# A change to a kernel

A Trainium2 kernel in raw Bass. Each change is traced through the code before it is run; then its result is given, and at the end why.

## The inputs

From the reference program:

~~~python
D_MODEL = 1024
BATCH = 1
SEQ = 1024
DEPTH = 1
HEAD_DIM = 64
D_A = D_MODEL // 4
D_B = 3 * D_MODEL // 8
D_C = 3 * D_MODEL // 8
D_MIX = D_A + D_B + D_C
N_HEADS_A = D_A // HEAD_DIM
N_BLOCKS_B = D_B // HEAD_DIM
N_HEADS_C = D_C // HEAD_DIM
CHUNK = 128
CONV_B = 4
LRU_C = 8.0
LORA_W = 64
LORA_A = 64
LORA_G = 128
D_FF = 2816
CONV_FF = 3
N_MOD = 6
EPS = 1e-6
LN_EPS = 1e-5
GN_EPS = 64e-5
P_A = 2 * D_A
P_B = 2 * D_B
P_C = 3 * D_C + LORA_W + LORA_A + LORA_G
P_IN = P_A + P_B + P_C
_first_inputs = first_inputs
_narrow_inputs = first_inputs
CHUNK_2 = 64
D_MIX_2 = D_MODEL
S5_WIDTH = D_MIX_2 // 2
S5_GROUP = 16
S5_GROUPS = S5_WIDTH // S5_GROUP
S5_STATE = 64
S5_DT_MIN = 0.001
S5_DT_MAX = 0.1
RET_WIDTH = D_MIX_2 - S5_WIDTH
RET_HEADS = 4
RET_DV = RET_WIDTH // RET_HEADS
RET_DK = RET_DV // 2
D_IN = S5_WIDTH + 2 * RET_HEADS * RET_DK + 2 * RET_WIDTH
CONV_W = 3
ROPE_BASE = 10000.0
DEEPNORM_ALPHA = (2.0 * DEPTH) ** 0.25
DEEPNORM_BETA = (8.0 * DEPTH) ** -0.25
def setup_inputs(seed=0):
    out = dict(first_inputs(seed))
    for name, value in second_inputs(seed + 1).items():
        if name != "x":
            out[name + "_2"] = value
    return out
def setup_inputs(seed=0):
    import zlib
    import numpy as np
    out = dict(_drawn_inputs(seed))
    spreads = {}
    factors = {'rwkv_k_k': 2.694, 's5_lambda_re_2': 3.237, 's5_glu_b_2': 8.0, 's5_out_gain_2': 4.303}
    for name, (base, spread) in spreads.items():
        noise = np.random.default_rng([zlib.crc32(name.encode()), seed]).standard_normal(out[name].shape)
        drawn = base * np.exp(spread * noise) if base else spread * noise
        out[name] = __import__('jax').numpy.asarray(drawn.astype(out[name].dtype))
    for name, factor in factors.items():
        out[name] = (out[name] * factor).astype(out[name].dtype)
    return out
~~~

## The kernel

This version passes the check below. Parts that the changes do not touch are left out, as marked.

~~~python
from contextlib import ExitStack
import numpy as np
import concourse.bass as bass
from concourse import mybir
F32 = mybir.dt.float32
BF16 = mybir.dt.bfloat16
F32R = mybir.dt.float32r
I32 = mybir.dt.int32
ALU = mybir.AluOpType
ACT = mybir.ActivationFunctionType
P = 128
D = 1024
S = 1024
# ... lines 14 to 17 left out
EPS = 1e-6
LN_EPS = 1e-5
# ... lines 20 to 40 left out
NVEC = _at
# ... lines 42 to 49 left out
NCONST = _at
# ... lines 51 to 54 left out
        at, n = CONST[name]
# ... lines 56 to 84 left out
    half = 32
# ... lines 86 to 91 left out
def build(nc, a):
    with ExitStack() as ctx:
        sems, counts = {}, {}
        def E(name):
            if name not in sems:
                sems[name] = ctx.enter_context(nc.semaphore(name))
            return sems[name]
        def sb(name, shape, dt=F32):
            return ctx.enter_context(nc.sbuf_tensor(name, shape, dt))
        with nc.sbuf_tensor("work", [P, 47, S], F32) as W:
# ... lines 102 to 109 left out
        par = sb("par", [P, NVEC])
        cst = sb("cst", [P, NCONST])
        sm = sb("small", [P, 320])
# ... lines 113 to 119 left out
        def w(slot):
            if slot >= 48:
                return EX[:, slot - 48, :]
            return W[:, slot, :] if slot < 47 else slot_47[:, :]
        def col(name, i=0, n=1):
            return par[:, COL[name] + i:COL[name] + i + n]
        def const(name):
            at, n = CONST[name]
            return cst[:, at:at + n]
        def small(at, n=1):
            return sm[:, at:at + n]
        def bank(b):
            return PT[b // 2][:, (b % 2) * 512:(b % 2) * 512 + 512]
        MOD, G1, G2, OMM, CLRU, NCLRU, OMKA, EPSC, PMID, PEND, STAT = 0, 48, 56, 64, 76, 80, 84, 88, 92, 116, 140
        RS, KKS, GNS = 220, 232, 248
        X, H = 0, 8
        U, V, T, XR, G, LRU2 = 16, 0, 2, 5, 18, 32
        RR, KK, VV, XWA, XG = 21, 24, 27, 30, 31
        Z, B, GG, BV = 0, 3, (6, 7, 32), (33, 34, 37)
        T1, T2, T3, T4 = 47, 48, 49, 50
        CB, MODRING = 33, 21
        WRAW, HLO = 35, 38
        CA, CB_, CC, CD = (8, 9, 10), (11, 12, 13), (14, 15, 38), (39, 40, 41)
# ... lines 143 to 146 left out
        plan, place, ordinal = [], {}, {}
        n_by = {"act": 0, "dve": 0}
        def use(name, eng):
            n_by[eng] += 1
            place[name] = len(plan)
            ordinal[name] = n_by[eng]
# ... lines 153 to 164 stand in the diff
            use(f"c{j}", "dve")
        BESIDE = (("c1", "c4", "c7"), ("c2", "c5", "c8"), ("o0", "o1", "o2"))
        for i in range(3):
            first, second, third = BESIDE[i]
# ... lines 169 to 184 left out
        for nm in ("ss2", "rb2", "ssf", "rbf"):
# ... lines 186 to 199 left out
        NJOBS2 = len(JOBS2)
        job2 = {nm: n for n, (nm, _) in enumerate(JOBS2)}
        for item in ORDER2:
# ... lines 203 to 209 left out
            else:
                for nm, eng in S5_STEPS[item[0]]:
                    use(f"{nm}{item[1]}", eng)
        for nm, eng in [("sc0", "dve"), ("kt0", "act"), ("sc1", "dve"), ("kt1", "act"), ("sc2", "dve"), ("sc3", "dve"),
# ... lines 214 to 228 stand in the diff
            counts[name] = counts.get(name, 0) + 1
            ins.then_inc(E(name), 1)
            eng.wait_ge(E(name), counts[name])
            return counts[name]
        def filled(eng, name):
            eng.wait_ge(E("pt_filled"), place[name] + 1)
        def emptied(eng, ins, name, who):
            did(eng, ins, f"pt_emptied_{who}")
        def claim(pe, name):
            at = place[name] - 4
# ... lines 239 to 245 stand in the diff
        def p1_raw(n):
            return M27[:, WRAW - 27 + n % 2, :]
        def p1_hi(n):
            return WR[:, n % 3, :]
        def p1_lo(n):
            return M45[:, :, :].rearrange("p a n -> p (a n)").bitcast(BF16)[:, (n % 3) * S:(n % 3) * S + S]
        def hi(slot):
            return HR[:, slot - H, :]
        def top_half(ap):
            return ap.bitcast(BF16)[:, 1::2]
        def lo(slot, i):
            return w(slot + i // 2).bitcast(BF16)[:, (i % 2) * S:(i % 2) * S + S]
        def token_sums(pe, name, src, rhs, n):
            claim(pe, name)
# ... lines 260 to 265 stand in the diff
            pe.wait_ge(E(ready[0]), ready[1])
            for st in range(8):
                ins = pe.matmul(pt(name)[:, st * P:(st + 1) * P], rows(st), const("ident"), start=True, stop=True,
                                skip_group_check=True)
            ins.then_inc(E("pt_filled"), 1)
        def one_row(st):
            return small(RS + st).to_broadcast([P, P])
        def head_rows(pe, name, ready, at):
            claim(pe, name)
            pe.wait_ge(E(ready[0]), ready[1])
            for st in range(8):
                for h in range(2):
                    ins = pe.matmul(pt(name)[h * HD:(h + 1) * HD, st * P:(st + 1) * P],
                                    small(at + 2 * st + h).to_broadcast([P, HD]), const("ident"), start=True, stop=True,
                                    skip_group_check=True)
# ... lines 281 to 284 left out
        def stats_matmuls(pe, name, src, n, weights, ready, per=1):
# ... lines 286 to 294 left out
        def linear(pe, name, weights, rhs_slots, wait=None, ready=None):
# ... lines 296 to 380 left out
            def V_(ins, name="dve_step"):
                return did(dve, ins, name)
# ... lines 383 to 588 left out
        def rstd_act(act, n):
            act.wait_ge(E("rstd_recip"), n)
            did(act, act.activation(small(RS, 8), small(RS, 8), ACT.Sqrt), "rstd_sqrt")
        def rstd_dve(dve, name, scale, eps):
            filled(dve, name)
            did(dve, dve.tensor_scalar(small(RS, 8), pt(name)[:, 0:8], scale, eps, ALU.mult, ALU.add), "pt_emptied_dve")
            did(dve, dve.reciprocal(small(RS, 8), small(RS, 8)), "rstd_recip")
# ... lines 596 to 611 left out
        def after_core_dve(dve):
            def V_(ins, name="dve_step"):
                return did(dve, ins, name)
# ... lines 615 to 617 left out
                V_(dve.tensor_tensor(w(Z + i), w(Z + i), pt(f"gm{i}")[:, :], ALU.subtract), "pt_emptied_dve")
# ... lines 619 to 642 left out
            for k in range(9):
# ... lines 644 to 646 left out
                if k > 0:
                    dve.wait_ge(E("rhs_hi"), 8 + k)
                    V_(dve.scalar_tensor_tensor(lo(HLO, k - 1), w(SQ2[k - 1]), small(MOD + 24 + k - 1),
                                                hi(H + k - 1).bitcast(F32),
                                                ALU.add, ALU.subtract), "rhs_split")
# ... lines 652 to 669 stand in the diff
            return HR[:, k, :] if t == 0 else HR0[:, k, :]
# ... lines 671 to 674 left out
        FH = FT // 2
        WCOLS = FH * P
# ... lines 677 to 679 left out
        def w_hi(n, cols):
            return WR[:, :, :].rearrange("p a n -> p (a n)")[:, (n % 2) * WCOLS:(n % 2) * WCOLS + cols]
        def w_lo(n, cols):
            flat = M45[:, :, :].rearrange("p a n -> p (a n)").bitcast(BF16)
            return flat[:, (n % 2) * WCOLS:(n % 2) * WCOLS + cols]
        def hidden_lo(j):
            return M27[:, j // 2, :].bitcast(BF16)[:, (j % 2) * S:(j % 2) * S + S]
        JOBS = 2 * (2 * FH + 8)
# ... lines 688 to 717 left out
        def ffn_pt(t, n):
            return PT[(FFN_PT[t] + n) % 4]
        def pt_released(at):
            t, half, i = at // JOBS, at % JOBS // (JOBS // 2), at % (JOBS // 2)
            if i < 2 * FH:
                return E("ffn_product" if i % 2 else "ffn_conv"), FT * t + FH * half + i // 2 + 1
            return E("ffn_added"), 16 * t + 8 * half + i - 2 * FH + 1
        def ffn_pe(pe, t):
# ... lines 726 to 749 stand in the diff
                        else:
# ... lines 751 to 760 stand in the diff
                    at = JOBS * t + n
                    pe.wait_ge(E("ffn_w_split"), at + 1)
                    pe.wait_ge(*pt_released(at - 4))
                    for ks in (range(FH - 1), (FH - 1,)):
                        for h in range(2):
                            seq = slice(h * 512, h * 512 + 512)
                            early = m == 0 and h == 0
                            ins = passes(ffn_pt(t, n)[:, seq], n, WCOLS, ks, lambda k: HH[:, k, seq],
                                         lambda k: hidden_lo(k)[:, seq], ks[0] == 0, ks[0] > 0,
                                         (lambda k: pe.wait_ge(E("ffn_hidden"), FT * t + FH * half + k + 1))
# ... lines 771 to 823 left out
        COS_, SIN_, BR, BRS, CLS, TMP = 32, 33, 34, 37, 6, 47
# ... lines 825 to 828 left out
        CL = flat28[:, 0:1152].rearrange("p (g j c) -> p g j c", g=8, j=9)
# ... lines 830 to 843 left out
        KZ, SCS, STB, QX = (28, 29, 30, 31), (32, 33, 37, 34), (5, 6), (22, 23)
        TS, YS, YSLO, YRLO = (38, 39, 40, 41), (16, 17, 18, 19), 38, 28
        RVS = GNS
# ... lines 847 to 869 left out
        def mixer2_sp(sp):
            def load(n):
                if n < NJOBS2:
                    if n < 2:
                        sp.wait_ge(E("ffn_w_split"), JOBS)
                    else:
                        sp.wait_ge(E("w_split"), NJOBS1 + n - 1)
                    sp.dma_start(p2_raw(n), p2_src(n)).then_inc(E(f"w_in{n % 2}"), 16)
# ... lines 878 to 881 left out
            sp.wait_ge(E("ffn_w_used"), JOBS)
            sp.dma_start(w(SCOEF)[:, 512:640], a["s5_cols"]).then_inc(E("s5_in"), 16)
            sp.dma_start(NROW, a["n_row"]).then_inc(E("s5_in"), 16)
            for k in range(8):
                if k < 7:
                    sp.wait_ge(E("x2"), k + 1)
# ... lines 888 to 900 stand in the diff
                        sp.wait_ge(E("pt_emptied_act"), ordinal[f"b2u{q}"])
# ... lines 902 to 911 left out
            sp.dma_start(W[:, GLUW:GLUW + 2, :], a["w_glu"]).then_inc(E("glu_in"), 16)
            filled(sp, "b2g3")
# ... lines 914 to 920 stand in the diff
            ffn_sp(sp, 1, a["w_up_2"], a["w_down_2"])
            for k in range(8):
                sp.wait_ge(E("x4_ready"), k + 1)
                sp.dma_start(a["out"][:, k, :], w(H + k)).then_inc(E("out"), 16)
            sp.wait_ge(E("out"), 128)
        def mixer2_pool(pool):
            def G_(ins, name="pool_step"):
                return did(pool, ins, name)
            def split_lo(n):
                if n < NJOBS2:
                    pool.wait_ge(E("w_hi"), NJOBS1 + n + 1)
                    G_(pool.tensor_tensor(p1_lo(n), p2_raw(n), p1_hi(n).bitcast(F32), ALU.subtract), "w_split")
# ... lines 933 to 953 left out
            def outputs(q):
                if q > 0:
                    pool.wait_ge(E("pt_filled"), place[f"yy{q - 1}"] + 1)
                dst = CL[:, :, 1:9, :]
# ... lines 958 to 961 left out
                dst = view(CLS)
                G_(pool.tensor_tensor(dst, bc(C2, q), pw(PWR, q, False, 1), ALU.mult))
                G_(pool.tensor_tensor(view(TMP), bc(C1, q), pw(PWI, q, False, 1), ALU.mult))
# ... lines 965 to 981 stand in the diff
                elif it[0] == "B" and it[1] < 3:
# ... lines 983 to 989 stand in the diff
                return pe.matmul(o, l, r, start=start, stop=stop, skip_group_check=True)
            def three(o, whi, wlo, xhi, xlo, first, last):
# ... lines 992 to 996 left out
            def proj2(it):
# ... lines 998 to 1000 left out
                for h in range(2):
                    seq = slice(h * 512, h * 512 + 512)
# ... lines 1003 to 1009 left out
                ins.then_inc(E("pt_filled"), 1)
            def first_pair():
                for n in range(2):
# ... lines 1013 to 1019 stand in the diff
                            ins = three(pt(f"b2u{n}")[:, seq], *weights(n, k), hi(H + k)[:, seq], lo(HLO, k)[:, seq],
                                        k == 0, k == 7)
                        if k == 7:
                            ins.then_inc(E("pt_filled"), 1)
            def values(r):
                for v in (2 * r, 2 * r + 1):
                    claim(pe, f"b2v{v}")
                for kp in range(4):
                    n = job2[f"V{r}k{kp}"]
                    pe.wait_ge(E("w_split"), NJOBS1 + n + 1)
                    for s in range(4):
                        tok = slice((4 * r + s) * P, (4 * r + s + 1) * P)
# ... lines 1032 to 1163 left out
            pe.wait_ge(E("pt_emptied_act"), ordinal["roB1"])
            for h in range(4):
                stats_matmuls(pe, f"rm{h}", SCS[h], 1, const("ones"), None)
            ones = const("ones")[:, 0:1]
# ... lines 1168 to 1181 stand in the diff
                    n = job2[f"p{part}{m // 2}"]
                    claim(pe, f"p{m}{part}")
                    if m % 2 == 0:
                        pe.wait_ge(E("w_split"), NJOBS1 + n + 1)
                    for h in range(2):
                        seq = slice(h * 512, h * 512 + 512)
# ... lines 1188 to 1197 left out
                    ins.then_inc(E("pt_filled"), 1)
            out_part("a", lambda k: HR0[:, k, :], lambda k: lo(YSLO, k), "y_s5_split")
            out_part("b", lambda k: HR0[:, 4 + k, :], lambda k: lo(YRLO, k), "y_ret_split")
            for t, sq, base in ((1, range(26, 34), 24), (2, range(0, 8), 32)):
# ... lines 1202 to 1214 stand in the diff
        def mixer2_act(act):
            def A_(dst, src, func, name, **kw):
                return did(act, act.activation(dst, src, func, **kw), name)
            TWO_PI = 6.283185
            ys = a["y_scratch"].rearrange("(g c) (s n) -> s c g n", c=16, s=8)
            def split_hi(n):
                if n < NJOBS2:
                    act.wait_ge(E(f"w_in{n % 2}"), 16 * ((NJOBS1 + 9 - n % 2) // 2 + n // 2 + 1))
                    A_(p1_hi(n), p2_raw(n), ACT.Copy, "w_hi")
            act.wait_ge(E("ffn_w_used"), JOBS)
# ... lines 1225 to 1309 left out
            for h in range(4):
                act.wait_ge(E("pt_emptied_dve"), ordinal[f"rm{h}"])
                A_(w(KZ[h]), w(SCS[h]), ACT.Square, "ret_squares")
# ... lines 1313 to 1325 stand in the diff
                else:
                    act.wait_ge(E("pt_emptied_dve"), ordinal["rs5"])
# ... lines 1328 to 1334 left out
            for t, sq in ((1, range(26, 34)), (2, range(0, 8))):
                for k in range(8):
                    if k < 7:
                        act.wait_ge(E("centered"), 7 * (t - 1) + k + 1)
# ... lines 1339 to 1344 stand in the diff
                        act.wait_ge(E("ln_scaled"), 7 * (t - 1) + k + 1)
                    else:
                        act.wait_ge(E("pt_emptied_dve"), ordinal[f"rl{t}"])
# ... lines 1348 to 1352 left out
        def mixer2_dve(dve):
            def V_(ins, name="dve_step"):
                return did(dve, ins, name)
# ... lines 1356 to 1409 left out
            def tables(q):
# ... lines 1411 to 1419 left out
                V_(dve.tensor_scalar(t, w(SIN_), 0.25, None, ALU.add))
# ... lines 1421 to 1426 stand in the diff
                    continue
# ... lines 1428 to 1436 left out
                    V_(dve.tensor_tensor(s, s, p, ALU.add), "pt_emptied_dve")
# ... lines 1438 to 1443 left out
                    V_(dve.tensor_tensor(w(TP), w(TP), pt(f"tp{q}")[:, :], ALU.add), "pt_emptied_dve")
# ... lines 1445 to 1449 left out
                    V_(dve.tensor_tensor(w(GS), pt(f"xx{q}")[:, :], w(COS_), ALU.mult), "pt_emptied_dve")
                    filled(dve, f"xs{q}")
                    V_(dve.tensor_tensor(w(BRS), pt(f"xs{q}")[:, :], w(SIN_), ALU.mult), "pt_emptied_dve")
# ... lines 1453 to 1501 left out
            dve.wait_ge(E("pt_emptied_act"), ordinal["glu3"])
# ... lines 1503 to 1507 left out
            def variance(h):
                filled(dve, f"rv{h}")
# ... lines 1510 to 1520 stand in the diff
                    V_(dve.scalar_tensor_tensor(w(YS[m]).rearrange("p (n s) -> p s n", s=8),
# ... lines 1522 to 1537 left out
            for m in range(8):
                filled(dve, f"p{m}a")
                dve.wait_ge(E(f"x_in{3 * (m // 4)}"), 32 if m >= 4 else 48)
                V_(dve.scalar_tensor_tensor(w(H + m), w(H + m), ALPHA, pt(f"p{m}a")[:, :], ALU.mult, ALU.add), "pt_emptied_dve")
            for m in range(8):
                filled(dve, f"p{m}b")
                V_(dve.tensor_tensor(w(H + m), w(H + m), pt(f"p{m}b")[:, :], ALU.add), "pt_emptied_dve")
                add_x(dve, 0, m)
            for t in (1, 2):
                filled(dve, f"lm{t}")
# ... lines 1548 to 1554 stand in the diff
                                                ALU.mult), "ln_scaled" if k < 7 else "pt_emptied_dve")
# ... lines 1556 to 1562 left out
                    ffn_dve(dve, 1, "ffn_conv_w_2", None, ALPHA)
# ... lines 1564 to 1580 stand in the diff
                    sp.wait_ge(E("mod_head"), 16)
# ... lines 1582 to 1584 left out
                sp.dma_start(W[:, at:at + 4, :], a["w_mod"][:, 16 + 4 * g:20 + 4 * g, :])                    .then_inc(E(f"mod_tail_in{g % 2}"), 16)
# ... lines 1586 to 1605 left out
        def _(pool):
            for n in range(NJOBS1):
                pool.wait_ge(E("w_hi"), n + 1)
                did(pool, pool.tensor_tensor(p1_lo(n), p1_raw(n), p1_hi(n).bitcast(F32), ALU.subtract), "w_split")
            core_pool(pool)
            pool.wait_ge(E("pt_emptied_dve"), ordinal["f4"])
            ffn_pool(pool, 0)
            mixer2_pool(pool)
            pool.wait_ge(E("pt_filled"), place["p7b"] + 1)
            ffn_pool(pool, 1)
# ... lines 1616 to 1628 stand in the diff
                if 0 in halves:
                    claim(pe, name)
                    pe.wait_ge(E("w_split"), n + 1)
# ... lines 1632 to 1639 stand in the diff
                        pe.matmul(out, top_half(p1_hi(n))[:, k * P:k * P + P], lo(HLO, k)[:, seq], start=False, stop=False,
                                  skip_group_check=True)
                    for k in range(8):
                        ins = pe.matmul(out, p1_lo(n)[:, k * P:k * P + P], top_half(hi(H + k)[:, seq]), start=False,
# ... lines 1644 to 1687 stand in the diff
            for j in (9, 10, 0, 3, 6):
# ... lines 1689 to 1702 left out
            for i in range(3):
                first, second, third = BESIDE[i]
# ... lines 1705 to 1717 left out
            after_core_pe(pe)
# ... lines 1719 to 1758 stand in the diff
            for i in range(3):
                filled(act, f"xr{i}")
# ... lines 1761 to 1833 left out
        def _(dve):
# ... lines 1835 to 1859 stand in the diff
            V_(dve.tensor_tensor(small(CLRU, 3), small(NCLRU, 3), col("lru_lambda", 0, 3), ALU.max), "lam_abs")
# ... lines 1861 to 1895 left out
                V_(dve.tensor_tensor(vv, vv, w(T + 1)[:, at:at + 256].unsqueeze(1).to_broadcast([P, 8, 256]), op), "v_normed")
# ... lines 1897 to 1925 left out
            V_(dve.tensor_tensor(small(MOD + 16, 32), small(MOD + 16, 32), col("b_mod", 16, 32), ALU.add), "dve_step")
# ... lines 1927 to 1960 left out
                V_(dve.tensor_scalar(small(KKS, 16), pt(f"kks{i}")[:, 0:16], 1e-24, None, ALU.max), "pt_emptied_dve")
                V_(dve.reciprocal(small(KKS, 16), small(KKS, 16)), "kk_recip")
                filled(dve, f"kkb{i}")
                V_(dve.tensor_tensor(kk, kk, pt(f"kkb{i}")[:, :], ALU.mult), "pt_emptied_dve")
# ... lines 1965 to 1978 left out
                V_(dve.tensor_tensor(w(BV[i]), pt(f"bon{i}")[:, :], v, ALU.mult), "pt_emptied_dve")
# ... lines 1980 to 1991 left out
    cols = np.concatenate([rows(g["s5_lambda_re_2"][0]), rows(g["s5_lambda_im_2"][0]), spread(g["s5_log_step_2"][0]),
                           np.tile(g["s5_d_2"][0].reshape(S5_G, 16).T, (8, 1))], 1)
    bc = np.concatenate([stack(bre, bim), stack(bim, bre), stack(cre, cim), stack(cim, cre)], 1).reshape(P, 2, 1024)
    w_in = g["w_in_2"][0]
# ... lines 1996 to 2027 left out
    w_in = g["w_in"][0]
# ... lines 2029 to 2031 left out
        "w_in": tiles(w_in), "w_v": w_in[:, 256:512].reshape(8, P, 256).transpose(1, 0, 2).reshape(P, 2, 1024),
# ... lines 2033 to 2052 left out
~~~

## The check

Each version is built for the chip and then run in the instruction-level simulator with its race detector on. The run must end, and the outputs must be finite and agree with the reference within bounds. A version can fail by a data race, a semaphore race, a deadlock, NaN or inf, wrong values, a read of memory that it has not written, or a refusal by the build. The simulator fills memory that was never written with NaN and refuses most reads of bytes that still belong to an earlier tile. The race detector takes semaphore waits and drains, with what follows from them, as order. Queue order serves between TensorE's matmuls and transposes, except in the row-tile case below; on another engine it does not order a compute instruction's write after an earlier compute instruction's read, whatever the distance. It also counts as data races, when nothing orders them, two engines on one PSUM bank and 32-partition quadrant, reads included; two matmuls from different row tiles of one tiling mode into one bank and quadrant; and two Pool instructions in which different Q7 cores both read or both write the same 16 partitions, the cores being counted from each operand's start partition. A wait on an engine's compute instruction covers its earlier compute instructions. Most reads of SBUF or PSUM bytes last written under another tensor's name are refused, padding included.

## Change 1, to the kernel above

~~~diff
--- before.py
+++ after.py
@@ -153,12 +153,14 @@
             plan.append((name, eng))
         def pt(name):
             return PT[place[name] % 4]
-        for nm, eng in [("ss1", "dve"), ("rb1", "dve"), ("uA0", "act"), ("vA0", "act"), ("vA1", "act"), ("uA1", "act"),
-                        ("xr0", "dve"), ("xr1", "dve"), ("xr2", "dve"),
-                        ("mx00", "dve"), ("mx01", "dve"), ("mx10", "dve"), ("mx11", "dve")]:
+        for nm, eng in [("ss1", "act"), ("cs1", "dve"), ("rb1", "dve"), ("uA0", "act"), ("uA1", "act"), ("vA0", "act"),
+                        ("vA1", "act"), ("xr0", "dve"), ("xr1", "dve"), ("xr2", "dve")]:
             use(nm, eng)
         for i in range(3):
             use(f"yg{i}", "act")
+            if i == 0:
+                for nm in ("mx00", "mx01", "mx10", "mx11"):
+                    use(nm, "dve")
             use(f"ra{i}", "act")
             use(f"ix{i}", "act")
         for j in (9, 10, 0, 3, 6):
@@ -214,15 +216,16 @@
                         ("glu0", "act"), ("glu1", "act"), ("glu2", "act"), ("glu3", "act"),
                         ("roA0", "act"), ("roA1", "act"), ("kv0", "dve"), ("kv1", "dve"), ("roB0", "act"), ("roB1", "act"),
                         ("rm0", "dve"), ("rm1", "dve"), ("rm2", "dve"), ("rm3", "dve"), ("rv0", "dve"), ("rv1", "dve"),
-                        ("ss5", "dve"), ("rv2", "dve"), ("rv3", "dve"), ("rs5", "dve"),
-                        ("rr0", "dve"), ("rr1", "dve"), ("rr2", "dve"), ("rr3", "dve")]:
+                        ("rv2", "dve"), ("rv3", "dve"), ("ss5", "dve"), ("rr0", "dve"), ("rr1", "dve"), ("rs5", "dve"),
+                        ("rr2", "dve"), ("rr3", "dve")]:
             use(nm, eng)
         for part in "ab":
             for m in range(8):
                 use(f"p{m}{part}", "dve")
         for t in (1, 2):
             use(f"lm{t}", "dve")
-            use(f"lv{t}", "dve")
+            use(f"lv{t}", "act")
+            use(f"lc{t}", "dve")
             use(f"rl{t}", "dve")
         FFN_PT = [place[nm] + 1 for nm in ("rb2", "rl1")]
         def did(eng, ins, name):
@@ -239,7 +242,7 @@
             if at >= 0:
                 other, who = plan[at]
                 pe.wait_ge(E(f"pt_emptied_{who}"), ordinal[other])
-        JOBS1 = [("uA0", 0), ("vA1", None), ("vA1", None), ("uA1", 1)] + [(f"xr{i}", 4 + i) for i in range(3)] + [
+        JOBS1 = [("uA0", 0), ("uA1", 1), ("vA1", None), ("vA1", None)] + [(f"xr{i}", 4 + i) for i in range(3)] + [
             (f"yg{i}", 7 + i) for i in range(3)] + [(f"c{j}", 10 + j) for j in (9, 10, 0, 3, 6, 1, 4, 7, 2, 5, 8)]
         NJOBS1 = len(JOBS1)
         job1 = {nm: n for n, (nm, _) in enumerate(JOBS1)}
@@ -260,6 +263,25 @@
             for st in range(8):
                 ins = pe.matmul(pt(name)[:, n * st:n * st + n], src[:, st * P:(st + 1) * P], rhs, start=True, stop=True,
                                 skip_group_check=True)
+            ins.then_inc(E("pt_filled"), 1)
+        ROW = 47
+        def row_sums(pe, name, src, counts):
+            claim(pe, name)
+            for k, s in enumerate(src):
+                pe.wait_ge(E("squares"), counts[k])
+                for h in range(2):
+                    ins = pe.matmul(pt(name)[0:1, h * 512:h * 512 + 512], const("ones")[:, 0:1],
+                                    w(s)[:, h * 512:h * 512 + 512], start=(k == 0), stop=(k == 7), skip_group_check=True)
+            ins.then_inc(E("pt_filled"), 1)
+        def row_kept(act, name):
+            filled(act, name)
+            emptied(act, act.activation(w(ROW)[0:1, :], pt(name)[0:1, :], ACT.Copy), name, "act")
+        def row_columns(pe, name, row):
+            claim(pe, name)
+            pe.wait_ge(E("pt_emptied_act"), ordinal[row])
+            for st in range(8):
+                ins = pe.matmul(pt(name)[:, st:st + 1], w(ROW)[0:1, st * P:(st + 1) * P], const("ones")[0:1, 0:1],
+                                start=True, stop=True, skip_group_check=True)
             ins.then_inc(E("pt_filled"), 1)
         def token_rows(pe, name, ready, rows):
             claim(pe, name)
@@ -652,18 +674,13 @@
             ffn_dve(dve, 0, "ffn_conv_w", lambda m: small(MOD + 40 + m), None)
             rstd_dve(dve, "ssf", 1.0 / D, EPS)
             filled(dve, "rbf")
-            for k in range(9):
-                if k < 8:
-                    V_(dve.scalar_tensor_tensor(w(X + k), w(X + k), col("norm_final", k), pt("rbf")[:, :], ALU.mult, ALU.mult),
-                       "x2" if k < 7 else "pt_emptied_dve")
-                if k > 0:
-                    dve.wait_ge(E("rhs_hi"), 16 + k)
-                    V_(dve.tensor_tensor(lo(HLO, k - 1), w(X + k - 1), hi(H + k - 1).bitcast(F32), ALU.subtract), "rhs_split")
+            for k in range(8):
+                V_(dve.scalar_tensor_tensor(w(X + k), w(X + k), col("norm_final", k), pt("rbf")[:, :], ALU.mult, ALU.mult),
+                   "x2" if k < 7 else "pt_emptied_dve")
         def add_square(dve, squares, base, k):
             if k >= 1:
                 dve.wait_ge(E("squares"), base + k + 1)
                 did(dve, dve.tensor_tensor(w(squares[0]), w(squares[0]), w(squares[k]), ALU.add), "square_sums")
-        X_ORDER = (0, 1, 4, 5, 2, 3, 6, 7)
         XSUM = (23, 38)
         XB = (X, H)
         def x_hi(t, k):
@@ -726,24 +743,42 @@
             def claim_first(n):
                 other, who = plan[FFN_PT[t] - 4 + n]
                 pe.wait_ge(E(f"pt_emptied_{who}"), ordinal[other])
-            def passes(out, n, cols, ks, x_hi, x_lo, first, last, wait=None):
+            def passes(out, n, cols, ks, rhs_hi, rhs_lo, first, last, wait=None):
                 for k in ks:
                     if wait:
                         wait(k)
-                    pe.matmul(out, w_hi(n, cols)[:, k * P:k * P + P], x_hi(k), start=first and k == ks[0], stop=False,
+                    pe.matmul(out, w_hi(n, cols)[:, k * P:k * P + P], rhs_hi(k), start=first and k == ks[0], stop=False,
                               skip_group_check=True)
                 for k in ks:
-                    pe.matmul(out, top_half(w_hi(n, cols))[:, k * P:k * P + P], x_lo(k), start=False, stop=False,
+                    pe.matmul(out, top_half(w_hi(n, cols))[:, k * P:k * P + P], rhs_lo(k), start=False, stop=False,
                               skip_group_check=True)
                 for k in ks:
-                    ins = pe.matmul(out, w_lo(n, cols)[:, k * P:k * P + P], top_half(x_hi(k)), start=False,
+                    ins = pe.matmul(out, w_lo(n, cols)[:, k * P:k * P + P], top_half(rhs_hi(k)), start=False,
                                     stop=last and k == ks[-1], skip_group_check=True)
                 return ins
+            def first_pair(t):
+                for n in range(2):
+                    pe.wait_ge(E("ffn_w_split"), JOBS * t + n + 1)
+                    claim_first(n)
+                for k in range(8):
+                    pe.wait_ge(E("rhs_split"), 8 + 8 * t + k + 1)
+                    for n in range(2):
+                        for h in range(2):
+                            seq = slice(h * 512, h * 512 + 512)
+                            ins = passes(ffn_pt(t, n)[:, seq], n, D, (k,), lambda k: x_hi(t, k)[:, seq],
+                                         lambda k: lo(HLO, k)[:, seq], k == 0, k == 7)
+                        if k == 7:
+                            ins.then_inc(E("ffn_w_used"), 1)
             n = 0
             for half in range(2):
                 for j in range(FH):
                     for g in range(2):
                         at = JOBS * t + n
+                        if half == 0 and j == 0:
+                            if g == 0:
+                                first_pair(t)
+                            n += 1
+                            continue
                         pe.wait_ge(E("ffn_w_split"), at + 1)
                         if n >= 4:
                             pe.wait_ge(*pt_released(at - 4))
@@ -751,10 +786,8 @@
                             claim_first(n)
                         for h in range(2):
                             seq = slice(h * 512, h * 512 + 512)
-                            early = half == 0 and j == 0 and g == 0 and h == 0
                             ins = passes(ffn_pt(t, n)[:, seq], n, D, range(8), lambda k: x_hi(t, k)[:, seq],
-                                         lambda k: lo(HLO, k)[:, seq], True, True,
-                                         (lambda k: pe.wait_ge(E("rhs_split"), 8 + 16 * t + k + 1)) if early else None)
+                                         lambda k: lo(HLO, k)[:, seq], True, True)
                         ins.then_inc(E("ffn_w_used"), 1)
                         n += 1
                 for m in range(8):
@@ -888,13 +921,14 @@
                 else:
                     sp.wait_ge(E("pt_emptied_dve"), ordinal["rbf"])
                 sp.dma_start(a["x2_scratch"][:, k, :], w(X + k)).then_inc(E("x2_out"), 16)
+            load(2)
             for it in ORDER2:
                 if isinstance(it, str):
                     for n in jobs_of(it):
-                        load(n + 2)
+                        load(n + 3)
                 if it == "u0":
                     sp.wait_ge(E("x2_out"), 128)
-                    sp.wait_ge(E("rhs_split"), 16 + 8)
+                    sp.wait_ge(E("x2_split"), 8)
                     sp.dma_start(w(RETC)[:, 0:768], a["ret"]).then_inc(E("ret_in"), 16)
                 if it == "q0":
                     for q in range(4):
@@ -914,7 +948,7 @@
             for h in range(2):
                 sp.dma_start(W[:, H + 4 * h:H + 4 * h + 4, :], a["x2_scratch"][:, 4 * h:4 * h + 4, :])\
                     .then_inc(E(f"x_in{3 * h}"), 16)
-            for n in range(job2["pa2"], NJOBS2):
+            for n in range(job2["pa3"], NJOBS2):
                 load(n)
             sp.wait_ge(E("y_ret_split"), 4)
             sp.wait_ge(E("w_split"), NJOBS1 + NJOBS2)
@@ -965,17 +999,21 @@
                 G_(pool.tensor_tensor(dst, dst, view(TMP), ALU.subtract), "cls_ready")
             split_lo(0)
             split_lo(1)
+            for k in range(8):
+                pool.wait_ge(E("rhs_hi"), 16 + k + 1)
+                G_(pool.tensor_tensor(lo(HLO, k), w(X + k), hi(H + k).bitcast(F32), ALU.subtract), "x2_split")
             pool.wait_ge(E("ffn_w_used"), JOBS)
             G_(pool.memset(BPAD, 0.0))
+            split_lo(2)
             pool.wait_ge(E("x2_out"), 128)
-            pool.wait_ge(E("rhs_split"), 16 + 8)
+            pool.wait_ge(E("x2_split"), 8)
             G_(pool.memset(w(P1), 0.0), "s5_zeroed")
             G_(pool.memset(w(P2), 0.0), "s5_zeroed")
             for it in ORDER2:
                 if isinstance(it, str):
                     for n in jobs_of(it):
-                        split_lo(n + 2)
-                    if it == "u3":
+                        split_lo(n + 3)
+                    if it == "u2":
                         pool.wait_ge(E("s5_coefs"), 1)
                         inputs(0)
                         outputs(0)
@@ -983,7 +1021,7 @@
                     inputs(it[1] + 1)
                 elif it[0] == "C" and it[1] < 3:
                     outputs(it[1] + 1)
-            for n in range(job2["pa2"], NJOBS2):
+            for n in range(job2["pa3"], NJOBS2):
                 split_lo(n)
         def mixer2_pe(pe):
             def mm(o, l, r, start=True, stop=True):
@@ -1013,7 +1051,7 @@
                     claim(pe, f"b2u{n}")
                     pe.wait_ge(E("w_split"), NJOBS1 + n + 1)
                 for k in range(8):
-                    pe.wait_ge(E("rhs_split"), 16 + k + 1)
+                    pe.wait_ge(E("x2_split"), k + 1)
                     for n in range(2):
                         for h in range(2):
                             seq = slice(h * 512, h * 512 + 512)
@@ -1168,14 +1206,13 @@
             def variance(h):
                 pe.wait_ge(E("ret_squares"), h + 1)
                 token_sums(pe, f"rv{h}", w(KZ[h]), ones, 1)
-            variance(0)
-            variance(1)
+            for h in range(4):
+                variance(h)
             pe.wait_ge(E("s5_sums"), 3)
             token_sums(pe, "ss5", w(YS[0]), ones, 1)
-            variance(2)
-            variance(3)
-            token_rows(pe, "rs5", ("rstd_sqrt", 4), one_row)
             for h in range(4):
+                if h == 2:
+                    token_rows(pe, "rs5", ("rstd_sqrt", 4), one_row)
                 token_rows(pe, f"rr{h}", ("ret_sqrt", h + 1), lambda st, h=h: small(RVS + 8 * h + st).to_broadcast([P, P]))
             def out_part(part, y_hi, y_lo, split):
                 for m in range(8):
@@ -1202,13 +1239,8 @@
                 if t == 2:
                     pe.wait_ge(E("ffn_added"), 32)
                 stats_matmuls(pe, f"lm{t}", [XSUM[t - 1]], 1, const("ones"), ("x_sums", 7 * t - 1))
-                claim(pe, f"lv{t}")
-                for k in range(8):
-                    pe.wait_ge(E("squares"), base + k + 1)
-                    for st in range(8):
-                        ins = pe.matmul(pt(f"lv{t}")[:, st:st + 1], w(sq[k])[:, st * P:(st + 1) * P], ones,
-                                        start=(k == 0 and st == 0), stop=(k == 7 and st == 7), skip_group_check=True)
-                ins.then_inc(E("pt_filled"), 1)
+                row_sums(pe, f"lv{t}", sq, range(base + 1, base + 9))
+                row_columns(pe, f"lc{t}", f"lv{t}")
                 token_rows(pe, f"rl{t}", ("rstd_sqrt", 4 + t), one_row)
                 if t == 1:
                     ffn_pe(pe, 1)
@@ -1313,13 +1345,10 @@
             for m in range(4):
                 act.wait_ge(E("s5_gated"), m + 1)
                 A_(w(YS[m]), w(TS[m]), ACT.Square, "s5_squares")
-            act.wait_ge(E("ret_recip"), 2)
-            for h in range(2):
+            for h in range(4):
+                act.wait_ge(E("ret_recip"), h + 1)
                 A_(small(RVS + 8 * h, 8), small(RVS + 8 * h, 8), ACT.Sqrt, "ret_sqrt")
             rstd_act(act, 4)
-            act.wait_ge(E("ret_recip"), 4)
-            for h in range(2, 4):
-                A_(small(RVS + 8 * h, 8), small(RVS + 8 * h, 8), ACT.Sqrt, "ret_sqrt")
             for m in range(4):
                 if m < 3:
                     act.wait_ge(E("y_s5"), m + 1)
@@ -1339,6 +1368,7 @@
                     else:
                         act.wait_ge(E("pt_emptied_dve"), ordinal[f"lm{t}"])
                     A_(w(sq[k]), w(H + k), ACT.Square, "squares")
+                row_kept(act, f"lv{t}")
                 rstd_act(act, 4 + t)
                 for k in range(8):
                     if k < 7:
@@ -1421,6 +1451,7 @@
                 V_(dve.tensor_scalar(w(GS), t, RND, RND, ALU.add, ALU.subtract))
                 V_(dve.tensor_tensor(t, t, w(GS), ALU.subtract), "s5_table_args")
             dve.wait_ge(E("x2_out"), 128)
+            dve.wait_ge(E("x2_split"), 8)
             tables(0)
             for it in ORDER2:
                 if isinstance(it, str):
@@ -1510,11 +1541,9 @@
                 V_(dve.tensor_scalar(small(RVS + 8 * h, 8), pt(f"rv{h}")[:, 0:8], 1.0 / P, LN_EPS, ALU.mult, ALU.add),
                    "pt_emptied_dve")
                 V_(dve.reciprocal(small(RVS + 8 * h, 8), small(RVS + 8 * h, 8)), "ret_recip")
-            variance(0)
-            variance(1)
+            for h in range(4):
+                variance(h)
             rstd_dve(dve, "ss5", 1.0 / 512, LN_EPS)
-            variance(2)
-            variance(3)
             filled(dve, "rs5")
             for m in range(5):
                 if m < 4:
@@ -1548,7 +1577,7 @@
                 for k in range(8):
                     V_(dve.scalar_tensor_tensor(w(H + k), pt(f"lm{t}")[:, :], -1.0 / D, w(H + k), ALU.mult, ALU.add),
                        "centered" if k < 7 else "pt_emptied_dve")
-                rstd_dve(dve, f"lv{t}", 1.0 / D, LN_EPS)
+                rstd_dve(dve, f"lc{t}", 1.0 / D, LN_EPS)
                 filled(dve, f"rl{t}")
                 for k in range(8):
                     V_(dve.scalar_tensor_tensor(w(H + k), w(H + k), col(f"ln{t}_g_2", k), pt(f"rl{t}")[:, :], ALU.mult,
@@ -1564,17 +1593,14 @@
         block = ctx.enter_context(nc.Block())
         @block.sync
         def _(sp):
-            for q in range(2):
-                sp.dma_start(W[:, X + 2 * q:X + 2 * q + 2, :], a["xT"][:, 2 * q:2 * q + 2, :]).then_inc(E(f"x_in{q}"), 16)
             sp.dma_start(w(CB), a["c_rows"]).then_inc(E("c_in"), 16)
-            for q in (0, 2):
-                sp.dma_start(W[:, 16 + 4 * q:20 + 4 * q, :] if q < 1 else W[:, 24:28, :],
-                             a["w_mod"][:, 4 * q:4 * q + 4, :]).then_inc(E(f"mod_in{q}"), 16)
+            for q in (2, 3, 0):
+                sp.dma_start(W[:, 16 + 4 * q:20 + 4 * q, :], a["w_mod"][:, 4 * q:4 * q + 4, :]).then_inc(E(f"mod_in{q}"), 16)
             def load(n):
                 nm, at = JOBS1[n]
                 if n >= 2:
                     sp.wait_ge(E("w_split"), n - 1)
-                src = a["w_v"][:, n - 1, :] if at is None else a["w_in"][at]
+                src = a["w_v"][:, n - 2, :] if at is None else a["w_in"][at]
                 sp.dma_start(p1_raw(n), src).then_inc(E(f"w_in{n % 2}"), 16)
             def load_mod(g):
                 if g == 0:
@@ -1616,13 +1642,8 @@
         @block.tensor
         def _(pe):
             pe.wait_ge(E("par_in"), 16)
-            claim(pe, "ss1")
-            for n, k in enumerate(X_ORDER):
-                pe.wait_ge(E("squares"), n + 1)
-                for st in range(8):
-                    ins = pe.matmul(pt("ss1")[:, st:st + 1], w(H + k)[:, st * P:(st + 1) * P], const("ones")[:, 0:1],
-                                    start=(n == 0 and st == 0), stop=(n == 7 and st == 7), skip_group_check=True)
-            ins.then_inc(E("pt_filled"), 1)
+            row_sums(pe, "ss1", range(H, H + 8), range(1, 9))
+            row_columns(pe, "cs1", "ss1")
             token_rows(pe, "rb1", ("rstd_sqrt", 1), one_row)
             def proj(name, halves=(0, 1)):
                 n = job1[name]
@@ -1632,8 +1653,6 @@
                 for h in halves:
                     out, seq = pt(name)[:, h * 512:h * 512 + 512], slice(h * 512, h * 512 + 512)
                     for k in range(8):
-                        if n == 0 and h == 0:
-                            pe.wait_ge(E("rhs_split"), k + 1)
                         pe.matmul(out, p1_hi(n)[:, k * P:k * P + P], hi(H + k)[:, seq], start=(k == 0), stop=False,
                                   skip_group_check=True)
                     for k in range(8):
@@ -1644,44 +1663,62 @@
                                         stop=(k == 7), skip_group_check=True)
                 if 1 in halves:
                     ins.then_inc(E("pt_filled"), 1)
-            proj("uA0")
+            for n in range(2):
+                claim(pe, f"uA{n}")
+                pe.wait_ge(E("w_split"), n + 1)
+            for k in range(8):
+                pe.wait_ge(E("rhs_split"), k + 1)
+                for n in range(2):
+                    for h in range(2):
+                        out, seq = pt(f"uA{n}")[:, h * 512:h * 512 + 512], slice(h * 512, h * 512 + 512)
+                        pe.matmul(out, p1_hi(n)[:, k * P:k * P + P], hi(H + k)[:, seq], start=(k == 0), stop=False,
+                                  skip_group_check=True)
+                        pe.matmul(out, top_half(p1_hi(n))[:, k * P:k * P + P], lo(HLO, k)[:, seq], start=False, stop=False,
+                                  skip_group_check=True)
+                        ins = pe.matmul(out, p1_lo(n)[:, k * P:k * P + P], top_half(hi(H + k)[:, seq]), start=False,
+                                        stop=(k == 7), skip_group_check=True)
+                    if k == 7:
+                        ins.then_inc(E("pt_filled"), 1)
             for g in range(2):
                 claim(pe, f"vA{g}")
                 if g == 0:
-                    pe.wait_ge(E("w_split"), 3)
+                    pe.wait_ge(E("w_split"), 4)
                 for t in range(4):
                     tok = slice((4 * g + t) * P, (4 * g + t + 1) * P)
                     out = pt(f"vA{g}")[:, t * 256:t * 256 + 256]
                     for k in range(8):
                         cols = slice((k % 4) * 256, (k % 4) * 256 + 256)
-                        pe.matmul(out, hi(H + k)[:, tok], p1_hi(1 + k // 4)[:, cols], start=(k == 0), stop=False,
+                        pe.matmul(out, hi(H + k)[:, tok], p1_hi(2 + k // 4)[:, cols], start=(k == 0), stop=False,
                                   skip_group_check=True)
                     for k in range(8):
                         cols = slice((k % 4) * 256, (k % 4) * 256 + 256)
-                        pe.matmul(out, lo(HLO, k)[:, tok], top_half(p1_hi(1 + k // 4))[:, cols], start=False, stop=False,
+                        pe.matmul(out, lo(HLO, k)[:, tok], top_half(p1_hi(2 + k // 4))[:, cols], start=False, stop=False,
                                   skip_group_check=True)
                     for k in range(8):
                         cols = slice((k % 4) * 256, (k % 4) * 256 + 256)
-                        ins = pe.matmul(out, top_half(hi(H + k)[:, tok]), p1_lo(1 + k // 4)[:, cols], start=False,
+                        ins = pe.matmul(out, top_half(hi(H + k)[:, tok]), p1_lo(2 + k // 4)[:, cols], start=False,
                                         stop=(k == 7), skip_group_check=True)
                 ins.then_inc(E("pt_filled"), 1)
-            for name in ("uA1", "xr0", "xr1", "xr2"):
+            for name in ("xr0", "xr1", "xr2"):
                 proj(name)
-            for i in range(2):
-                for hh in range(2):
-                    nm = f"mx{i}{hh}"
-                    claim(pe, nm)
-                    if i == 0 and hh == 0:
-                        pe.wait_ge(E("v_normed"), 2)
-                        pe.wait_ge(E("spatial_masked"), 1)
-                    for st in range(8):
-                        ins = pe.matmul(pt(nm)[:, st * P:(st + 1) * P],
-                                        W[:, V:V + 2, :].rearrange("p a (b n) -> p (a b) n", n=256)[:, st, i * P:(i + 1) * P],
-                                        w(T)[:, (2 * i + hh) * P:(2 * i + hh + 1) * P], start=True, stop=True,
-                                        skip_group_check=True)
-                    ins.then_inc(E("pt_filled"), 1)
+            def mix(i, hh):
+                nm = f"mx{i}{hh}"
+                claim(pe, nm)
+                if i == 0 and hh == 0:
+                    pe.wait_ge(E("v_normed"), 2)
+                    pe.wait_ge(E("spatial_masked"), 1)
+                for st in range(8):
+                    ins = pe.matmul(pt(nm)[:, st * P:(st + 1) * P],
+                                    W[:, V:V + 2, :].rearrange("p a (b n) -> p (a b) n", n=256)[:, st, i * P:(i + 1) * P],
+                                    w(T)[:, (2 * i + hh) * P:(2 * i + hh + 1) * P], start=True, stop=True,
+                                    skip_group_check=True)
+                ins.then_inc(E("pt_filled"), 1)
             for i in range(3):
                 proj(f"yg{i}")
+                if i == 0:
+                    for pair in range(2):
+                        for hh in range(2):
+                            mix(pair, hh)
                 for g, nm in enumerate(("ra", "ix")):
                     linear(pe, f"{nm}{i}", lambda k, g=g, i=i: lru_w[:, g, i, :], [XR + i],
                            lambda i=i: (pe.wait_ge(E("pt_emptied_dve"), ordinal[f"xr{i}"]), pe.wait_ge(E("lru_w_in"), 16)))
@@ -1719,40 +1756,39 @@
             mixer2_pe(pe)
         @block.scalar
         def _(act):
-            for q in (2, 3):
+            for q in range(4):
                 act.dma_start(W[:, X + 2 * q:X + 2 * q + 2, :], a["xT"][:, 2 * q:2 * q + 2, :]).then_inc(E(f"x_in{q}"), 16)
-            act.dma_start(cst[:, :], a["const"]).then_inc(E("par_in"), 16)
-            for q in (1, 3):
-                act.dma_start(W[:, 16 + 4 * q:20 + 4 * q, :], a["w_mod"][:, 4 * q:4 * q + 4, :]).then_inc(E(f"mod_in{q}"), 16)
-                if q == 1:
-                    act.dma_start(par[:, :], a["vectors"]).then_inc(E("vec_in"), 16)
+                if q == 0:
+                    act.dma_start(cst[:, :], a["const"]).then_inc(E("par_in"), 16)
+            act.dma_start(par[:, :], a["vectors"]).then_inc(E("vec_in"), 16)
+            act.dma_start(W[:, 20:24, :], a["w_mod"][:, 4:8, :]).then_inc(E("mod_in1"), 16)
             def split_hi(n):
                 if n < NJOBS1:
                     act.wait_ge(E(f"w_in{n % 2}"), 16 * (n // 2 + 1))
                     did(act, act.activation(p1_hi(n), p1_raw(n), ACT.Copy), "w_hi")
-            for n, k in enumerate(X_ORDER):
+            act.wait_ge(E("c_in"), 16)
+            did(act, act.activation(w(CB), w(CB), ACT.Silu), "c_act")
+            for k in range(8):
                 act.wait_ge(E(f"x_in{k // 2}"), 16)
                 did(act, act.activation(w(H + k), w(X + k), ACT.Square), "squares")
-                if n == 3:
-                    act.wait_ge(E("c_in"), 16)
-                    did(act, act.activation(w(CB), w(CB), ACT.Silu), "c_act")
+            row_kept(act, "ss1")
             rstd_act(act, 1)
             split_hi(0)
+            split_hi(1)
             for k in range(8):
                 if k < 7:
                     act.wait_ge(E("h_scaled"), k + 1)
                 else:
                     act.wait_ge(E("pt_emptied_dve"), ordinal["rb1"])
                 did(act, act.activation(hi(H + k), w(X + k), ACT.Identity, bias=small(MOD + k)), "rhs_hi")
-            split_hi(1)
             split_hi(2)
             def tile_done(name):
                 if name == "vA1":
-                    split_hi(4)
                     split_hi(5)
+                    split_hi(6)
                 elif name in job1:
                     split_hi(job1[name] + 3)
-            for nm, dst in (("uA0", U), ("vA0", V), ("vA1", V + 1), ("uA1", U + 1)):
+            for nm, dst in (("uA0", U), ("uA1", U + 1), ("vA0", V), ("vA1", V + 1)):
                 filled(act, nm)
                 emptied(act, act.activation(w(dst), pt(nm)[:, :], ACT.Gelu_apprx_tanh), nm, "act")
                 tile_done(nm)
@@ -1835,25 +1871,33 @@
             def V_(ins, name="dve_step"):
                 return did(dve, ins, name)
             dve.wait_ge(E("c_act"), 1)
-            for n, q in enumerate((0, 1, 3, 2)):
+            def mod_head(q):
                 dve.wait_ge(E(f"mod_in{q}"), 16)
                 for m in range(4 * q, 4 * q + 4):
                     V_(dve.tensor_tensor_reduce(w(16 + m), w(16 + m), w(CB), 1.0, 0.0, ALU.mult, ALU.add, small(MOD + m)),
                        "mod_head")
-                if n == 1:
-                    rstd_dve(dve, "ss1", 1.0 / D, EPS)
+                if q < 2:
+                    V_(dve.tensor_tensor(small(MOD + 4 * q, 4), small(MOD + 4 * q, 4), col("b_mod", 4 * q, 4), ALU.add))
+            def scaled(k):
+                V_(dve.scalar_tensor_tensor(w(X + k), w(X + k), small(G1 + k), pt("rb1")[:, :], ALU.mult, ALU.mult),
+                   "h_scaled" if k < 7 else "pt_emptied_dve")
+            mod_head(2)
+            mod_head(3)
             dve.wait_ge(E("vec_in"), 16)
-            V_(dve.tensor_tensor(small(MOD, 16), small(MOD, 16), col("b_mod", 0, 16), ALU.add))
+            V_(dve.tensor_tensor(small(MOD + 8, 8), small(MOD + 8, 8), col("b_mod", 8, 8), ALU.add))
             V_(dve.scalar_tensor_tensor(small(G1, 8), small(MOD + 8, 8), 1.0, col("norm_mix", 0, 8), ALU.add, ALU.mult))
+            rstd_dve(dve, "cs1", 1.0 / D, EPS)
+            mod_head(0)
             filled(dve, "rb1")
-            for k in range(9):
-                if k < 8:
-                    V_(dve.scalar_tensor_tensor(w(X + k), w(X + k), small(G1 + k), pt("rb1")[:, :], ALU.mult, ALU.mult),
-                       "h_scaled" if k < 7 else "pt_emptied_dve")
-                if k > 0:
-                    dve.wait_ge(E("rhs_hi"), k)
-                    V_(dve.scalar_tensor_tensor(lo(HLO, k - 1), w(X + k - 1), small(MOD + k - 1), hi(H + k - 1).bitcast(F32),
-                                                ALU.add, ALU.subtract), "rhs_split")
+            for k in range(4):
+                scaled(k)
+            mod_head(1)
+            for k in range(8):
+                if k < 4:
+                    scaled(k + 4)
+                dve.wait_ge(E("rhs_hi"), k + 1)
+                V_(dve.scalar_tensor_tensor(lo(HLO, k), w(X + k), small(MOD + k), hi(H + k).bitcast(F32), ALU.add,
+                                            ALU.subtract), "rhs_split")
             V_(dve.tensor_scalar(small(OMM, 11), col("rwkv_mu", 0, 11), -1.0, 1.0, ALU.mult, ALU.add))
             V_(dve.tensor_scalar(small(OMKA, 3), col("rwkv_k_a", 0, 3), -1.0, 1.0, ALU.mult, ALU.add))
             V_(dve.tensor_scalar(small(NCLRU, 3), col("lru_lambda", 0, 3), -1.0, None, ALU.mult))
~~~

### Trace

**1. Hunks in order.**
- Plan: `ss1` becomes "act", `cs1` is added, u/v are reordered, and `mx*` moves after `yg0`. `ss5`/`rs5` move among `rv*`/`rr*`, `lv{t}` becomes "act", and `lc{t}` is added. This alters `place`, `ordinal` and the PT ring slots.
- JOBS1: `uA1` is job 1 and vA is jobs 2 and 3.
- `row_sums`, `row_kept`, `row_columns` are new. They use row 0 of slot 47 and PT.
- The x2 split moves from Vector to Pool (`x2_split`), and mixer 2's weight loads run three ahead.
- FFN `first_pair` is new, with parameters renamed in `passes`.
- Mixer 2 PE/Act/Vector: variances 0..3 come first, then `ss5`; `rs5` is issued between `rr1` and `rr2`.
- Start-up: DMAs are redistributed, `mod_head` is split up, and `uA0`/`uA1` are interleaved.

**2. Row sums, first use.** `pt("ss1")[0:1, h*512:...]` takes a [128,1] ones operand and 512 columns, so each h fills one bank. `start=(k == 0)` comes once per bank and `stop` at k=7. `row_kept` copies 1024 floats to `w(47)[0:1,:]` through ScalarE, which may read PSUM. `row_columns` uses K=1, M=128, N=1, writing [128,1] columns 0..7. Every matmul there has `start=True`. The Trainium skill's PSUM page says that flag clears bits and not data, so earlier columns stay. Is row 47 written before it is read? `pe.wait_ge(E("pt_emptied_act"), ordinal[row])` with ordinal["ss1"]=1 orders it. The name is the same `slot_47` on both sides.

**3. Start-up ordinals.** Act emits ss1, uA0, uA1, vA0, vA1, which is the plan's act order. Vector emits cs1 (inside `rstd_dve`), then rb1 at `scaled(7)`. Does `scaled` run 0..7 in order? It runs 0..3, then 4..7 inside the second loop, so `h_scaled` counts 1..7 match. At k=0, `rhs_hi` 1 needs only `h_scaled` 1 and mod values; `mod_head(0)` precedes `scaled(0)`, and `mod_head(1)` precedes `scaled(4)`. That closes.

**4. Weight ring in pass 1.** `split_hi(3)` comes after uA0, `split_hi(4)` after uA1, 5 and 6 after vA1, and 7 after xr0. Ring depth 3: job 3 reuses job 0, whose last matmul carries uA0's increment. Job 5 reuses job 2, read last by vA1. For vA, `src = a["w_v"][:, n - 2, :]` gives 0 and 1 for n=2 and 3, and PE reads `p1_hi(2 + k // 4)` after `w_split` 4. Consistent.

**5. mx move.** The ring is ss1 0, cs1 1, rb1 2, uA0 3, uA1 0, vA0 1, vA1 2, xr0 3, xr1 0, xr2 1, yg0 2, mx00 3, mx01 0, mx10 1, mx11 2, ra0 3. `mx11` claims `yg0`, emptied by Act with no mx dependence. Relative dve and act orders are unchanged here. The core's use of `bank(b)` is left out, so its interaction with the one-tile shift cannot be judged.

**6. FFN first_pair.** Jobs 0 and 1 occupy separate halves `(n % 2) * WCOLS`. `claim_first(0)` for t=1 meets plan[place rl1 −3] = lm1, and `claim_first(1)` meets lv1 on "act". The waits on `rhs_split` 8+8t+k+1 run 9..16 for t=0 and 17..24 for t=1, consistent with the eight final-norm splits leaving that counter. The later loop skips n=0 and 1 with `n += 1`. Good on the printed lines.

**7. x2 split on Pool.** `pool.wait_ge(E("rhs_hi"), 16 + k + 1)` orders each read of `w(X+k)` after Act's split. PE, SP and Vector now wait on `x2_split`; Vector's added wait of 8 precedes `tables(0)`. No printed line leaves the old count of 24 in mixer 2.

**8. Variance section: do plan order and emission order agree?** Let K be the number of dve empties through `ss5`. The new plan gives rr0=K+1, rr1=K+2, rs5=K+3, rr2=K+4, rr3=K+5. The old plan gave rs5=K+1 and rr0..rr3=K+2..K+5. Vector in the new text does `variance(0..3)`, `rstd_dve(dve, "ss5", ...)` (count K), then directly `filled(dve, "rs5")` and `for m in range(5)` over `w(YS[m])`. No rr empty stands between ss5 and that loop, and the loop is not moved. So rs5's empty looks to be count K+1, as in the passing version, where rs5's ordinal was K+1.

**9. Who waits on it?** Act, for m=3: `act.wait_ge(E("pt_emptied_dve"), ordinal["rs5"])`, now K+3. That needs two more Vector empties after rs5's own, which are those of rr0 and rr1. Vector's loop runs to m=4 although `if m < 4` holds only for the scaling. This is the shape of other split loops, such as the `range(9)` one in `after_core_dve`, where trip k handles k−1 after Act has rounded it. The rest of the loop (lines 1522 on) is left out, but out_part "a" waits on `y_s5_split` and reads `lo(YSLO, k)`. Trip m=4 therefore very probably waits for Act's rounding of m=3.

**10. Hand run.** Vector m=0..2 gives `y_s5` 1..3, and Act rounds three tiles. Vector m=3 raises `pt_emptied_dve` to K+1. Act at m=3 wants K+3. Vector at m=4 wants Act's fourth rounding. The rr empties follow in Vector's queue, so neither moves. Can PE break it? PE only fills rr tiles; it does not raise `pt_emptied_dve`. Pool has no such increment either.

**11. A second fault from the same numbers.** PE's claim of `rr3` looks four back to rr0, ordinal K+1, which rs5's empty meets before rr0 is read. PE may overwrite rr0's PSUM tile early. The conflicting Vector read of rr0 lies behind the stalled loop, so it would not be reached first.

**12. lv/lc at the tail.** lm1, lv1, lc1, rl1 are four tiles, and 60 FFN jobs keep the ring at multiple of four. `lm2` waits `ffn_added` 32. At t=2 the write of row 47 follows `filled` of lv2, hence after lc1's read. In order.

**13. Forecast.** The row-sum path, the Pool split and the paired matmuls close on printed lines. The rs5 reorder on PE and in the plan has no matching reorder on Vector, so Act is forecast to wait for a count that Vector can only reach past its own wait on Act. That holds on every schedule, so a hang is expected first. A data race on rr0's tile is the alternative if the unseen loop body does not wait on Act.

Verdict before the run: it deadlocks (chance of passing: 7 in 100).

### Result

The version deadlocked.

~~~text
DeadlockException: Deadlock detected!
simulate(): machine quiescent with 8 timeline(s) still parked — deadlock:
  Core 0: ACT waits for DVE, DVE waits for ACT.
  Core 0: ACT is stuck at I-15685 (Activation, kernel.py:1249): pt_emptied_dve (Sem119) is 90 and must be >= 92. DVE I-19140 (TensorScalarPtr, kernel.py:1560) would add 1, but comes 2 instructions after I-19137, where DVE is stuck; 25 more instructions would add to it.
  Core 0: DVE is stuck at I-19137 (TensorTensor, kernel.py:1556): y_s5_hi (Sem245) is 3 and must be >= 4. ACT I-15685 (Activation, kernel.py:1249) would add 1, but ACT is stuck at it.
  Core 0: PE is stuck at I-10464 (EventSemaphore, just before kernel.py:1028): pt_emptied_dve (Sem119) is 90 and must be >= 91. DVE I-19140 (TensorScalarPtr, kernel.py:1560) would add 1, but comes 2 instructions after I-19137, where DVE is stuck; 25 more instructions would add to it.
  Core 0: SP is stuck at I-373 (DMACopy, kernel.py:910): w_split (Sem110) is 44 and must be >= 45. PL I-1307 (TensorTensor, kernel.py:966) would add 1, but PL is stuck at it; 4 more instructions would add to it.
  Core 0: PL is stuck at I-1307 (TensorTensor, kernel.py:966): w_hi (Sem144) is 44 and must be >= 45. ACT I-15701 (Activation, kernel.py:1249) would add 1, but comes 10 instructions after I-15685, where ACT is stuck; 4 more instructions would add to it.
~~~

## Trying a fix

Steps 8 to 10 found this: 90 is K+1, rs5's empty, while ACT wants 92, K+3, and DVE stands at y_s5_hi 4. A repair must put rs5 before rr0 in plan and PE order; Vector's rr lines are left out. Step 11's early claim goes too.

~~~diff
--- before.py
+++ after.py
@@ -217,5 +217,5 @@
                         ("roA0", "act"), ("roA1", "act"), ("kv0", "dve"), ("kv1", "dve"), ("roB0", "act"), ("roB1", "act"),
                         ("rm0", "dve"), ("rm1", "dve"), ("rm2", "dve"), ("rm3", "dve"), ("rv0", "dve"), ("rv1", "dve"),
-                        ("rv2", "dve"), ("rv3", "dve"), ("ss5", "dve"), ("rr0", "dve"), ("rr1", "dve"), ("rs5", "dve"),
+                        ("rv2", "dve"), ("rv3", "dve"), ("ss5", "dve"), ("rs5", "dve"), ("rr0", "dve"), ("rr1", "dve"),
                         ("rr2", "dve"), ("rr3", "dve")]:
             use(nm, eng)
@@ -1211,7 +1211,6 @@
             pe.wait_ge(E("s5_sums"), 3)
             token_sums(pe, "ss5", w(YS[0]), ones, 1)
+            token_rows(pe, "rs5", ("rstd_sqrt", 4), one_row)
             for h in range(4):
-                if h == 2:
-                    token_rows(pe, "rs5", ("rstd_sqrt", 4), one_row)
                 token_rows(pe, f"rr{h}", ("ret_sqrt", h + 1), lambda st, h=h: small(RVS + 8 * h + st).to_broadcast([P, P]))
             def out_part(part, y_hi, y_lo, split):
~~~

The ordinal of rs5 becomes 90, which Vector reaches before its last wait on Act, and rr0 to rr3 become 91 to 94 in Vector's order. Then rr3 claims rs5 and p0a claims rr0, each after its read. The tile total stays, so FFN_PT is unchanged. The remaining risk is a fault further on that the hang hid, in row 47 at lv1 and lv2, first_pair at t=1, or the last weight loads; those close on printed lines. Chance of passing: 83 in 100.

The patched version passed the check.

The run confirms that `rs5` ahead of `rr0` ends the hang and that nothing it hid fails; the version was not run on a chip. It is a cure, giving up `rr0` and `rr1` ahead of `rs5` on PE. The try's "those close on printed lines" is false: ScalarE's `split_hi` calls in mixer 2 are left out. Its "must" is too strong: moving Vector's releases could also serve. That Vector empties `rr0` to `rr3` in that order was a guess.

## Why change 1 failed

`pt_emptied_dve` counts Vector's releases as Vector makes them, while a wait takes its threshold from `ordinal[name]`, numbered in plan order; the two orders must agree. The rule comes from the code. Before the change the plan listed `rs5` ahead of the `rr` tiles, as Vector releases them. A chip would be harmed: the code's own waits form the cycle, and the Trainium skill's page on debugging hangs names unsatisfiable semaphore waits as a hang's cause.

The trace in hindsight. The forecast was right. Steps 8 to 10 decided it, and they hold.

Step 9 rested on left-out lines for "very probably waits for Act's rounding of m=3"; the message confirms it with `y_s5_hi` 3 of 4. Step 5 left the core's use of `bank(b)` open; the patched version keeps that shift and passed.

Step 11's second fault is real in the code. PE's 91, likely `p0a` claiming `rr1`, shows that it likely got past `rr3`'s claim at 90. The later read of `rr0` was not run. The patched version lacks this fault: `rr3` claims `rs5`, whose own release makes the 90, and `rr0`'s tile goes to `p0a`, which waits for 91, now the ordinal of `rr0`.

To carry over. When tiles are reordered in a plan whose ordinals serve as semaphore thresholds, compare the plan order per engine with the order in which that engine actually releases the tiles. A mismatch can hang one wait and let another claim pass too early.
